# A change to a kernel

A Trainium2 kernel in Tile for eight cores. Each change is traced through the code before it is run; then its result is given, and at the end why.

## The inputs

From the reference program:

~~~python
D_MODEL = 1024
BATCH = 1
SEQ = 512
DEPTH = 1
HEAD_DIM = 64
DSA_HEADS = 8
DSA_LATENT = 128
IDX_HEADS = 8
IDX_DIM = 32
DSA_TOPK_MAX = 256
NSA_HEADS = 8
NSA_KV_HEADS = 2
NSA_GROUP = NSA_HEADS // NSA_KV_HEADS
CMP_LEN = 32
CMP_STRIDE = 16
CMP_HIDDEN = 128
SLC_LEN = 64
SLC_TOPN = 16
WINDOW = 512
FORCE_BONUS = 1e6
Q_BLOCK = 128
D_FF = 4 * D_MODEL
RMS_EPS = 1e-6
NEG_INF = -1e30
WIDTH_A = DSA_HEADS * HEAD_DIM
WIDTH_B = NSA_HEADS * HEAD_DIM
NSA_KV_W = NSA_KV_HEADS * HEAD_DIM
COL_SIZES = (WIDTH_A, DSA_LATENT, IDX_HEADS * IDX_DIM, IDX_DIM, IDX_HEADS,
             WIDTH_B, 6 * NSA_KV_W, 3 * NSA_HEADS, 2 * D_MODEL)
D_IN = WIDTH_A + DSA_LATENT + IDX_HEADS * IDX_DIM + IDX_DIM + IDX_HEADS + WIDTH_B + 6 * NSA_KV_W + 3 * NSA_HEADS + 2 * D_MODEL
kernel_name = "hybrid_dsa_nsa_gated_block"
_drawn_inputs = setup_float32
def setup_float32(seed: int = 0) -> dict:
    key = jax.random.key(0)
    ks = jax.random.split(key, 24)
    f32 = jnp.float32
    L, dh = DEPTH, HEAD_DIM
    def nrm(k, shape, scale):
        return jax.random.normal(k, shape, f32) * scale
    def gain(k, n):
        return 1.0 + 0.05 * jax.random.normal(k, (DEPTH, n), f32)
    return {
        "x": nrm(ks[0], (BATCH, SEQ, D_MODEL), 1.0),
        "g_mix": gain(ks[1], D_MODEL),
        "w_in": nrm(ks[2], (L, D_MODEL, D_IN), D_MODEL ** -0.5),
        "g_q_a": gain(ks[3], dh),
        "g_k_a": gain(ks[4], dh),
        "g_lat_a": gain(ks[5], DSA_LATENT),
        "w_uk_a": nrm(ks[6], (L, DSA_LATENT, dh), DSA_LATENT ** -0.5),
        "w_uv_a": nrm(ks[7], (L, DSA_LATENT, dh), DSA_LATENT ** -0.5),
        "g_q_b": gain(ks[8], dh),
        "g_kc_b": gain(ks[9], dh),
        "g_ks_b": gain(ks[10], dh),
        "g_kw_b": gain(ks[11], dh),
        "pe_cmp_b": nrm(ks[12], (L, CMP_LEN, dh), 0.1),
        "phi_k1_b": nrm(ks[13], (L, CMP_LEN * dh, CMP_HIDDEN), (CMP_LEN * dh) ** -0.5),
        "phi_k2_b": nrm(ks[14], (L, CMP_HIDDEN, dh), CMP_HIDDEN ** -0.5),
        "phi_v1_b": nrm(ks[15], (L, CMP_LEN * dh, CMP_HIDDEN), (CMP_LEN * dh) ** -0.5),
        "phi_v2_b": nrm(ks[16], (L, CMP_HIDDEN, dh), CMP_HIDDEN ** -0.5),
        "w_up_a": nrm(ks[17], (L, WIDTH_A, D_MODEL), WIDTH_A ** -0.5),
        "w_up_b": nrm(ks[18], (L, WIDTH_B, D_MODEL), WIDTH_B ** -0.5),
        "w_out": nrm(ks[19], (L, D_MODEL, D_MODEL), D_MODEL ** -0.5),
        "g_mlp": gain(ks[20], D_MODEL),
        "w_ff1": nrm(ks[21], (L, D_MODEL, D_FF), D_MODEL ** -0.5),
        "w_ff2": nrm(ks[22], (L, D_FF, D_MODEL), D_FF ** -0.5),
    }
def setup_float32(seed=0):
    import zlib
    import numpy as np
    out = dict(_drawn_inputs(seed))
    spreads = {}
    factors = {'g_q_a': 5.941,
     'g_k_a': 7.701,
     'g_lat_a': 3.301,
     'g_q_b': 8.0,
     'g_kc_b': 23.464,
     'g_ks_b': 8.0,
     'g_kw_b': 8.0,
     'pe_cmp_b': 3.113}
    for name, (base, spread) in spreads.items():
        noise = np.random.default_rng([zlib.crc32(name.encode()), seed]).standard_normal(out[name].shape)
        drawn = base * np.exp(spread * noise) if base else spread * noise
        out[name] = __import__('jax').numpy.asarray(drawn.astype(out[name].dtype))
    for name, factor in factors.items():
        out[name] = (out[name] * factor).astype(out[name].dtype)
    return out
def setup_inputs():
    return {k: jnp.asarray(v).astype(jnp.bfloat16) for k, v in setup_float32(0).items()}
~~~

## The kernel

This version passes the check below. Parts that the changes do not touch are left out, as marked.

~~~python
import numpy as np
import ml_dtypes
from contextlib import ExitStack
from concourse import mybir
import concourse.bass as bass
BF = mybir.dt.bfloat16
F16 = mybir.dt.float16
F32 = mybir.dt.float32
ACT = mybir.ActivationFunctionType
ALU = mybir.AluOpType
AX = mybir.AxisListType
NEG = -1e30
EPS = 1e-6
G8 = [list(range(8))]
C8 = ("core_a", "core_b", "hbm")
SYNC = mybir.DependencyInfo(mybir.DependencyClass.Sync, mybir.DependencyReason.DATA)
def input_shard_spec():
    return {
        "w_ff1": (None, None, C8),
        "w_ff2": (None, C8, None),
    }
def _tables():
    bf = ml_dtypes.bfloat16
    p = np.arange(128)
    E = np.zeros((128, 2, 4, 8, 16))
# ... lines 26 to 31 left out
    ones128 = np.full((128, 128), 1 / 128)
    hm = np.zeros((8, 16, 8, 3))
    for h in range(8):
        hm[h, :, h, :] = 1
    U = np.zeros((128, 2, 8, 16))
    for c in range(8):
        U[0:2, 0, c, :] = 2.0 ** -(2 * (c % 4) + c // 4 + 1)
        U[0:2, 1, c, :] = 2.0 ** -(c + 1)
    for i in range(16):
        U[2 + i, :, :, i] = 1
    cbf = np.concatenate([blk64, ones128, hm.reshape(128, 24), U.reshape(128, 256), E.reshape(128, 1024)], 1)
    S = np.zeros((128, 64))
    S[p, p % 64] = 1
    swap = np.zeros((128, 128))
    swap[p, (p + 64) % 128] = 1
    cf = np.concatenate([S, swap, np.eye(128), np.concatenate([S.T, 0 * S.T], 0)], 1)
    corebf = np.zeros((8, 128, 544))
    coref = np.zeros((8, 128, 260))
    srel = np.arange(-384, 128)
    for r in range(8):
        corebf[r, 0, :512] = (srel // 128) * 128
        corebf[r, 1, :512] = srel % 128
        for i in range(16):
            corebf[r, 2 + i, :512] = np.where(srel > 8 * i + r, NEG, 0)
        t = 8 * np.arange(64) + r
        c = np.arange(32)
        bad = (16 * c[None] + 31 > t[:, None]) | (c[None] == 31)
        corebf[r, :64, 512:544] = np.where(bad, NEG, 0)
        for half in range(2):
            s = 256 * half + np.arange(256)
            coref[r, half * 64:half * 64 + 64, :256] = np.where(s[None] > t[:, None], NEG, 0)
        tt = 8 * (16 * np.arange(4)[None, None] + np.arange(16)[None, :, None]) + r
        coref[r, :, 256:260] = np.broadcast_to(tt >= 31, (8, 16, 4)).reshape(128, 4)
    return np.eye(128).astype(bf), cbf.astype(bf), cf.astype(np.float32), corebf.astype(bf), coref.astype(np.float32)
def kernel(tc, ins, outs):
    nc = tc.nc
    V, A, T, SP, PL = nc.vector, nc.scalar, nc.tensor, nc.sync, nc.gpsimd
    pid = nc.partition_id()
    x = ins["x"][0]
    w_in = ins["w_in"][0]
    id_np, cbf_np, cf_np, corebf_np, coref_np = _tables()
    id_d = nc.inline_tensor(id_np, name="id_d")
    cbf_d = nc.inline_tensor(cbf_np, name="cbf_d")
    cf_d = nc.inline_tensor(cf_np, name="cf_d")
    corebf_d = nc.inline_tensor(corebf_np, name="corebf_d")
    coref_d = nc.inline_tensor(coref_np, name="coref_d")
    vb_dram = nc.dram_tensor("vb_all", [64, 8, 256], F16)
    va_dram = nc.dram_tensor("va_all", [64, 8, 128], F16)
    with ExitStack() as es:
        P = es.enter_context(tc.sbuf_pool(name="sb", bufs=1))
        W2 = es.enter_context(tc.sbuf_pool(name="w2", bufs=3))
        psA = es.enter_context(tc.psum_pool(name="psA", bufs=2))
        psS = es.enter_context(tc.psum_pool(name="psS", bufs=3))
        psT = es.enter_context(tc.psum_pool(name="psT", bufs=2))
        psO = es.enter_context(tc.psum_pool(name="psO", bufs=1))
        def bank(pool, shape):
            n = int(np.prod(shape[1:]))
            t = pool.tile([128, 512], F32, tag="b", name="ps")
            ap = t[0:shape[0], 0:n]
            if len(shape) == 3:
                ap = ap.rearrange("p (a b) -> p a b", a=shape[1])
            elif len(shape) == 4:
                ap = ap.rearrange("p (a b c) -> p a b c", a=shape[1], b=shape[2])
            return ap
        es2 = ExitStack()
        pe_ = es2.enter_context(tc.sbuf_pool(name="early", bufs=1))
        early = {"xo", "junk", "widx", "wk4", "wkv", "wqb", "wqbp", "w1", "hT32", "dg", "kI", "acc"}
        WE = es2.enter_context(tc.sbuf_pool(name="we", bufs=2))
        def sb(name, shape, dt=BF, pool=None):
            return (pool or (pe_ if name in early else P)).tile(shape, dt, name=name)
        xo = sb("xo", [64, 1024])
        SP.dma_start(out=xo[:], in_=x.rearrange("(i r) d -> r i d", r=8)[bass.ds(pid, 1)].rearrange("o i d -> (o i) d"))
        ident_t = sb("ident", [128, 128])
        A.dma_start(out=ident_t[:], in_=id_d[:, :])
        gm = sb("gm", [16, 128])
        A.dma_start(out=gm[0:8, :], in_=ins["g_mix"].rearrange("o (k p) -> (o k) p", p=128))
        A.dma_start(out=gm[8:16, :], in_=ins["g_mlp"].rearrange("o (k p) -> (o k) p", p=128))
        cf = sb("cf", [128, 448], F32)
        wsrc = w_in.rearrange("(k p) c -> p k c", p=128)
        widx = sb("widx", [128, 8, 296])
        SP.dma_start(out=widx[:], in_=wsrc[:, :, 640:936])
        SP.dma_start(out=cf[:], in_=cf_d[:, :])
        gv = sb("gv", [16, 128])
        PL.memset(gv[:], 0.0)
        PL.dma_start(out=gv[0:1, :], in_=ins["g_lat_a"][0:1, :])
        for row, nm in ((1, "g_q_a"), (2, "g_k_a"), (3, "g_q_b"), (4, "g_ks_b"), (5, "g_kw_b"), (6, "g_kc_b")):
            PL.dma_start(out=gv[row:row + 1, :].rearrange("o (a b) -> o a b", a=2),
                         in_=ins[nm][0:1, :].unsqueeze(1).to_broadcast([1, 2, 64]))
        coref = sb("coref", [128, 260], F32)
        cbf = sb("cbf", [128, 1560])
        corebf = sb("corebf", [128, 544])
        bulk = []
        keep = {}
        def load(out, in_, after=None):
            d = SP.dma_start(out=out, in_=in_)
            n = 2 if "late" in keep else 3
            if len(bulk) >= n:
                tc.add_manual_dep(d.ins, bulk[-n].ins.name, SYNC, reason="throttle")
            if after is not None:
                tc.add_manual_dep(d.ins, after.ins.name, SYNC, reason="order")
            bulk.append(d)
        wkv = sb("wkv", [128, 8, 792])
        wc = sb("wc", [128, 8, 128])
        wqa = sb("wqa", [128, 8, 512])
        wukv = sb("wukv", [128, 2, 64])
        w1 = sb("w1", [128, 2, 4, 128])
        pe2 = sb("pe2", [4, 2, 64])
        wqb = sb("wqb", [128, 8, 512])
        w2 = sb("w2", [128, 2, 64])
        wgm = sb("wgm", [128, 8, 256])
        wup = sb("wup", [128, 2, 4, 1024])
        load(wkv[:, 0:2, 256:], wsrc[:, 0:2, 1704:2240])
        def loads2(after):
            for k in (2, 4, 6):
                load(wkv[:, k:k + 2, 256:], wsrc[:, k:k + 2, 1704:2240], after)
            SP.dma_start(out=coref[:], in_=coref_d[bass.ds(pid, 1), :, :].rearrange("o p c -> (o p) c"))
            load(cbf[:, 0:536], cbf_d[:, 0:536])
            for k in range(0, 8, 2):
                load(wqb[:, k:k + 2], wsrc[:, k:k + 2, 936:1448])
            load(corebf[:], corebf_d[bass.ds(pid, 1), :, :].rearrange("o p c -> (o p) c"))
            load(cbf[:, 536:1048], cbf_d[:, 536:1048])
            for k in range(0, 8, 4):
                load(wkv[:, k:k + 4, 0:256], wsrc[:, k:k + 4, 1448:1704])
            pesrc = ins["pe_cmp_b"][0].rearrange("(l r) d -> r l d", r=8)[bass.ds(pid, 1)].rearrange("o l d -> (o l) d")
            SP.dma_start(out=pe2[:], in_=pesrc.unsqueeze(1).to_broadcast([4, 2, 64]))
            for kv, nm in enumerate("kv"):
                src = ins["phi_%s1_b" % nm][0].rearrange("(l r d) h -> r d l h", l=4, r=8)[bass.ds(pid, 1)].rearrange("o d l h -> (o d) l h")
                for s in range(2):
                    load(w1[64 * s:64 * s + 64, kv], src)
            load(cbf[:, 1048:], cbf_d[:, 1048:])
            load(wc[:], wsrc[:, :, 512:640])
            SP.dma_start(out=wukv[:, 0], in_=ins["w_uk_a"][0])
            SP.dma_start(out=wukv[:, 1], in_=ins["w_uv_a"][0])
            SP.dma_start(out=w2[:, 0], in_=ins["phi_k2_b"][0])
            SP.dma_start(out=w2[:, 1], in_=ins["phi_v2_b"][0])
            load(wgm[:], wsrc[:, :, bass.ds(pid * 256 + 2240, 256)])
        def loads3():
            for k in range(0, 8, 2):
                load(wqa[:, k:k + 2], wsrc[:, k:k + 2, 0:512])
            srcb = ins["w_up_b"][0].rearrange("(s q d) c -> s d q c", s=2, q=4, d=64)
            for s in range(2):
                load(wup[64 * s:64 * s + 64, 1], srcb[s])
            srca = ins["w_up_a"][0].rearrange("(q p) c -> p q c", q=4)
            for q in range(0, 4, 2):
                load(wup[:, 0, q:q + 2], srca[:, q:q + 2])
        ident = ident_t[:]
        blk64 = cbf[:, 0:128]
        ones128 = cbf[:, 128:256]
        hm = cbf[:, 256:280]
        U = cbf[:, 280:536].rearrange("p (m c) -> p m c", m=2)
        Eg = cbf[:, 536:1048].rearrange("p (g c) -> p g c", g=4)
        Eh = cbf[:, 536:1560].rearrange("p (h g c) -> p h g c", h=2, g=4)
        Sf = cf[:, 0:64]
        swapf = cf[:, 64:192]
        identf = cf[:, 192:320]
        dupf = cf[0:64, 320:448]
        Tpos = corebf[:, 0:512]
        cmask = corebf[0:64, 512:543]
        caus0 = coref[:, 0:256]
        rowv = coref[:, 256:260]
        kIall = sb("kIall", [128, 8, 2, 64])
        KT = sb("KT", [128, 8, 2, 64], F16)
        KTa = sb("KTa", [128, 8, 64], F16)
        zall = sb("zall", [128, 8, 124], F16)
        hall = sb("hall", [128, 8, 8, 64], F16)
        gall = sb("gall", [128, 8, 2, 64])
        xall = [sb("xall%d" % i, [128, 8, 8, 32]) for i in range(2)]
# ... lines 199 to 204 left out
        cc = es.enter_context(tc.collective(
            replica_groups=G8,
            shared_outs=[kIall[:], KT[:], zall[:], hall[:], gall[:], xall[0][:], xall[1][:], xres[0][:], xres[1][:], r2all[:],
                         fall[0][:], fall1[0][:], fall1[1][:], yall[0][:], yall1[0][:], yall1[1][:], vb_dram[:, :, :], va_dram[:, :, :], KTa[:]],
            sems=19))
        sems = iter(cc.sems)
        def gather(dst, src, pat, rearr=False):
            s = next(sems)
            kw = {"rearrange" if rearr else "repeat": pat}
            inc = cc.remote_dma_broadcast_einops(dst, src, remote_sem=s, **kw)
            cc.wait_inc(s, inc, acquire=[dst])
        A2A = "R p S f -> S p R f"
# ... lines 217 to 228 left out
        for nm in "ab":
            qbd[nm] = sb("bh" + nm, [128, 4, 2, 4, 16], F16)
            PL.memset(qbd[nm][:], 0.0)
        gps = bank(psT, [128, 16])
        T.matmul(gps, lhsT=gm[:], rhs=ident[0:16, 0:16], start=True, stop=True)
        xps = bank(psT, [128, 8, 64])
        for k in range(8):
            T.matmul(xps[:, k, :], lhsT=xo[:, 128 * k:128 * k + 128], rhs=ident[0:64, 0:64], start=True, stop=True)
        junk = sb("junk", [64, 1024])
        ss = sb("ss", [64, 1], F32)
        A.activation(out=junk[:], in_=xo[:], func=ACT.Square, accum_out=ss[:])
        gT = sb("gT", [128, 16], F32)
        V.tensor_copy(gT[:], gps)
        hT32 = sb("hT32", [128, 8, 64], F32)
        V.tensor_tensor(out=hT32[:], in0=xps, in1=gT[:, 0:8].unsqueeze(2).to_broadcast([128, 8, 64]), op=ALU.mult)
        rr = sb("rr", [64, 1], F32)
        A.activation(out=rr[:], in_=ss[:], func=ACT.Ln, scale=1.0 / 1024, bias=epst[0:64, :])
        A.activation(out=rr[:], in_=rr[:], func=ACT.Exp, scale=-0.5)
        hhi = sb("hhi", [128, 8, 64])
        A.copy(hhi[:], hT32[:])
        dg = sb("dg", [64, 64], F32)
        V.tensor_scalar(out=dg[:], in0=ident[0:64, 0:64], scalar1=rr[:], scalar2=None, op0=ALU.mult)
        wk4 = sb("wk4", [128, 8, 4, 32])
        V.tensor_copy(wk4[:], widx[:, :, 256:288].unsqueeze(2).to_broadcast([128, 8, 4, 32]))
        rps = bank(psA, [128, 64])
        T.matmul(rps, lhsT=onesf[0:64, :], rhs=dg[:], start=True, stop=True)
        R = sb("R", [128, 64], F32)
        hlo = sb("hlo", [128, 8, 64])
        V.tensor_tensor(out=hlo[:], in0=hT32[:], in1=hhi[:], op=ALU.subtract)
        V.tensor_copy(R[:], rps)
        xT = sb("xT", [128, 8, 64])
        A.copy(xT[:], xps)
        def proj(out, lhs, hs=None):
            hs = hs or (hhi, hlo)
            n = 8 * len(hs)
            i = 0
            for h in hs:
                for k in range(8):
                    T.matmul(out, lhsT=lhs(k), rhs=h[:, k, :], start=(i == 0), stop=(i == n - 1))
                    i += 1
        def proj_tok(out, rhs, hs):
            n = 8 * len(hs)
            i = 0
            for h in hs:
                for k in range(8):
                    T.matmul(out, lhsT=h[:, k, :], rhs=rhs(k), start=(i == 0), stop=(i == n - 1))
                    i += 1
        def rstd(out, ps):
            A.activation(out=out, in_=ps, func=ACT.Ln, bias=epst[:])
            A.activation(out=out, in_=out, func=ACT.Exp, scale=-0.5)
        def sigm(out, e, in_, scale):
            A.activation(out=e, in_=in_, func=ACT.Exp, scale=-scale)
            PL.tensor_scalar(out=e, in0=e, scalar1=1e18, scalar2=None, op0=ALU.min)
            A.activation(out=e, in_=e, func=ACT.Ln, bias=onet[0:e.shape[0], :])
            A.activation(out=out, in_=e, func=ACT.Exp, scale=-1.0)
# ... lines 284 to 287 left out
        kI = sb("kI", [128, 64], F32)
        V.tensor_tensor(out=kI[:], in0=kps, in1=R[:], op=ALU.mult)
# ... lines 290 to 294 left out
        def warm(n, rhs):
            wb = bank(psT, [128, 512])
            for _ in range(n):
                T.matmul(wb, lhsT=ident, rhs=rhs, start=True, stop=True)
# ... lines 299 to 311 left out
        hr = sb("hr", [128, 8, 64], F16)
        PL.tensor_tensor(out=hr[:], in0=hT32[:], in1=R[:].unsqueeze(1).to_broadcast([128, 8, 64]), op=ALU.mult)
        acc = sb("acc", [128, 512], F32)
        for pr in range(4):
# ... lines 316 to 327 left out
            rl = WE.tile([128, 512], F32, tag="rl", name="rl")
# ... lines 329 to 336 left out
        for j, (a, b) in enumerate(((2, 1), (4, 3), (5, 3), (6, 3))):
            PL.tensor_scalar(out=kg[:, j:j + 1], in0=gvT[:, a:a + 1], scalar1=gvT[:, b:b + 1], scalar2=0.125,
                             op0=ALU.mult, op1=ALU.mult)
        KTo = sb("KTo", [128, 2, 64], F16)
        KTao = sb("KTao", [128, 64], F16)
        Co = sb("Co", [128, 2, 64], F16)
        Vo = sb("Vo", [64, 384], F16)
        sqk = sb("sqk", [128, 3, 64])
        rk = sb("rk", [128, 3, 64], F32)
        HR = (hr,)
        wqbp = sb("wqbp", [128, 8, 4, 2, 64])
        wq2 = wqb[:].rearrange("p k (s q d) -> p s k q d", s=2, q=4)
        def perm(k):
            for h in range(2):
                (PL if h and k < 6 else V).tensor_copy(wqbp[:, k:k + 2, :, h, :], wq2[:, h, k:k + 2])
        perm(0)
        swp = bank(psA, [128, 2, 64])
        proj(swp[:, 0, :], lambda k: wkv[:, k, 256:384], HR)
        proj(swp[:, 1, :], lambda k: wkv[:, k, 512:640], HR)
        A.activation(out=sqk[:, 1:3], in_=swp, func=ACT.Square)
        sps = bank(psS, [128, 256])
        for half in range(2):
            T.matmul(sps[64 * half:64 * half + 64, :], lhsT=Sf, rhs=acc[:, 256 * half:256 * half + 256], start=True, stop=True)
        sc = sb("sc", [128, 256], F32)
        V.tensor_tensor(out=sc[:], in0=sps, in1=caus0, op=ALU.add)
        m8 = sb("m8", [128, 128], F32)
        wk = sb("wk", [128, 256], F32)
        tkq = []
        for rd in range(16):
            tkq.append(lambda rd=rd: V.max(out=m8[:, 8 * rd:8 * rd + 8], in_=(sc if rd == 0 else wk)[:]))
            if rd < 15:
                tkq.append(lambda rd=rd: V.match_replace(out=wk[:], in_to_replace=m8[:, 8 * rd:8 * rd + 8],
                                                         in_values=(sc if rd == 0 else wk)[:], imm_value=-3e38))
        def tk(n):
            for _ in range(n):
                if tkq:
                    tkq.pop(0)()
        def merge(sc):
            tps = bank(psT, [128, 128])
            T.matmul(tps, lhsT=swapf, rhs=m8[:], start=True, stop=True)
            tm = sb("tm", [128, 128], F32)
            V.tensor_tensor(out=tm[:], in0=m8[:], in1=tps[:, ::-1], op=ALU.max)
            thr = sb("thr", [128, 1], F32)
            V.tensor_reduce(out=thr[:], in_=tm[:], axis=AX.X, op=ALU.min)
            mneg = sb("mneg", [128, 256])
            V.tensor_scalar(out=mneg[:], in0=sc[:], scalar1=thr[:], scalar2=NEG, op0=ALU.is_lt, op1=ALU.mult)
            return mneg
        rq = {nm: sb("rq" + nm, [128, 4, 64], F32) for nm in "ab"}
        def q1(nm, ps):
            sq = sb("sq" + nm, [128, 4, 64])
            A.activation(out=sq[:], in_=ps, func=ACT.Square)
            return sq
        def q2(nm, sq):
            ps = bank(psT, [128, 4, 64])
            T.matmul(ps, lhsT=blk64, rhs=sq[:], start=True, stop=True)
            rstd(rq[nm][:], ps)
        def q3(nm, ps):
            for s in range(2):
                sl = slice(64 * s, 64 * s + 64)
                V.tensor_tensor(out=qbd[nm][sl, :, s], in0=ps[sl].rearrange("p q (g i) -> p g q i", g=4),
                                in1=rq[nm][sl].rearrange("p q (g i) -> p g q i", g=4), op=ALU.mult)
        vsp = bank(psA, [64, 2, 128])
        proj_tok(vsp, lambda k: wkv[:, k, 256:768].rearrange("p (a b) -> p a b", b=128)[:, 1::2, :], HR)
        k2 = bank(psT, [128, 2, 64])
        T.matmul(k2, lhsT=blk64, rhs=sqk[:, 1:3], start=True, stop=True)
        rstd(rk[:, 1:3], k2)
        tk(1)
        perm(2)
        tk(1)
        perm(4)
        perm(6)
        for j in (1, 2):
            V.scalar_tensor_tensor(out=KTo[:, j - 1], in0=swp[:, j - 1], scalar=kg[:, j:j + 1], in1=rk[:, j], op0=ALU.mult, op1=ALU.mult)
        gather(KT[:], KTo[:], "R p a f -> S p R a f")
        A.copy(Vo[:, 128:384].rearrange("p (a b) -> p a b", a=2), vsp)
        gather(vb_dram[:, :, :], Vo[:, 128:384], "R p f -> S p R f")
        tk(1)
        gbp = bank(psT, [64, 24])
        proj_tok(gbp, lambda k: wkv[:, k, 768:792], HR)
        gbs = sb("gbs", [64, 24])
        A.copy(gbs[:], gbp)
        qbps = bank(psO, [128, 4, 64])
        for q in range(4):
            proj(qbps[:, q, :], lambda k: wqbp[:, k, q].rearrange("p s d -> p (s d)"), HR)
        cmp_ps = bank(psA, [128, 2, 64])
        for j in range(2):
            proj(cmp_ps[:, j, :], lambda k: wkv[:, k, 128 * j:128 * j + 128], HR)
        tk(2)
        sqb = q1("b", qbps)
        A.copy(Co[:], cmp_ps)
        pep = bank(psT, [128, 4])
        T.matmul(pep, lhsT=pe2[:].rearrange("p b d -> p (b d)"), rhs=ident[0:4, 0:4], start=True, stop=True)
        peT = sb("peT", [128, 4])
        A.copy(peT[:], pep)
        q2("b", sqb)
        zo = sb("zo", [128, 2, 2, 31], F16)
        zps = []
        for s in range(2):
            zp = bank(psS, [128, 2, 31])
            sl = slice(64 * s, 64 * s + 64)
            for kv in range(2):
                for l in range(4):
                    T.matmul(zp[:, kv], lhsT=w1[sl, kv, l, :], rhs=Co[sl, kv, l:l + 61:2], start=(l == 0), stop=(l == 3))
            zps.append(zp)
        bps = bank(psT, [128, 2])
        for kv in range(2):
            for l in range(4):
                T.matmul(bps[:, kv:kv + 1], lhsT=w1[0:64, kv, l, :], rhs=peT[0:64, l:l + 1], start=(l == 0), stop=(l == 3))
        bia = sb("bia", [128, 2], F32)
        A.copy(bia[:], bps)
        gep = bank(psT, [128, 4, 24])
        for g in range(4):
            T.matmul(gep[:, g, :], lhsT=Eg[0:64, g, :], rhs=gbs[:], start=True, stop=True)
        tk(3)
        q3("b", qbps)
        for s in range(2):
            V.tensor_tensor(out=zo[:, :, s], in0=zps[s], in1=bia[:].unsqueeze(2).to_broadcast([128, 2, 31]), op=ALU.add)
        gather(zall[:], zo[:].rearrange("p a b c -> p (a b c)"), "R p f -> S p R f")
        gather(hall[:], hr[:], "R p k f -> S p R k f")
        es2.close()
        late = es.enter_context(tc.sbuf_pool(name="late", bufs=1, reuse_waits="tile"))
        Vt = sb("Vt", [128, 4, 384], F16)
        SP.dma_start(out=Vt[:, :, 128:384], in_=vb_dram[:, :, :].rearrange("(j i) r f -> (i r) j f", j=4))
        loads3()
        gm1 = sb("gm1", [128, 4, 24], F32)
        V.tensor_tensor(out=gm1[:], in0=gep, in1=hm.unsqueeze(1).to_broadcast([128, 4, 24]), op=ALU.mult)
        gs = sb("gs", [128, 4, 3], F32)
        V.tensor_reduce(out=gs[:], in_=gm1[:].rearrange("p g (h m) -> p g m h", m=3), axis=AX.X, op=ALU.add)
        gate = sb("gate", [128, 4, 3], F32)
        gse = sb("gse", [128, 4, 3], F32)
        sigm(gate[:], gse[:], gs[:], 1.0)
        qa, qb = qbd["a"], qbd["b"]
        ca = {}
        def lat1():
            wuk2 = sb("wuk2", [128, 2, 64])
            PL.tensor_copy(wuk2[:], wukv[:, 0].unsqueeze(1).to_broadcast([128, 2, 64]))
            cps = bank(psS, [128, 64])
            proj(cps, lambda k: wc[:, k, :], HR)
            pc = sb("pc", [128, 64], F32)
            V.tensor_copy(pc[:], cps)
            sqc = sb("sqc", [128, 64])
            PL.tensor_tensor(out=sqc[:], in0=pc[:], in1=pc[:], op=ALU.mult)
            ca.update(wuk2=wuk2, pc=pc, sqc=sqc)
        def lat2():
            c2 = bank(psS, [128, 64])
            T.matmul(c2, lhsT=ones128, rhs=ca["sqc"][:], start=True, stop=True)
            rc = sb("rc", [128, 64], F32)
            rstd(rc[:], c2)
            ca["rc"] = rc
        def lat2b():
            chi = sb("chi", [128, 64], F16)
            V.scalar_tensor_tensor(out=chi[:], in0=ca["pc"][:], scalar=gvT[:, 0:1], in1=ca["rc"][:], op0=ALU.mult, op1=ALU.mult)
            ca["chi"] = chi
        def lat3():
            kap = bank(psS, [128, 64])
            T.matmul(kap, lhsT=ca["wuk2"][:].rearrange("p a b -> p (a b)"), rhs=ca["chi"][:], start=True, stop=True)
            pka = sb("pka", [128, 64], F32)
            A.copy(pka[:], kap)
            PL.tensor_tensor(out=sqk[:, 0], in0=pka[:], in1=pka[:], op=ALU.mult)
            ca["pka"] = pka
            vap = bank(psS, [64, 128])
            T.matmul(vap, lhsT=ca["chi"][:], rhs=wukv[:, 1].unsqueeze(1).to_broadcast([128, 2, 64]), start=True, stop=True)
            A.copy(Vo[:, 0:128], vap)
            gather(va_dram[:, :, :], Vo[:, 0:128], "R p f -> S p R f")
        def lat4():
            k2a = bank(psS, [128, 64])
            T.matmul(k2a, lhsT=blk64, rhs=sqk[:, 0], start=True, stop=True)
            rstd(rk[:, 0], k2a)
        def lat4b():
            V.scalar_tensor_tensor(out=KTao[:], in0=ca["pka"][:], scalar=kg[:, 0:1], in1=rk[:, 0], op0=ALU.mult, op1=ALU.mult)
            gather(KTa[:], KTao[:], "R p f -> S p R f")
        def qa1():
            qaps = bank(psS, [128, 4, 64])
            for q in range(4):
                proj(qaps[:, q, :], lambda k: wqa[:, k, 128 * q:128 * q + 128], HR)
            ca["qa"] = sb("qas", [128, 4, 64], F32)
            A.copy(ca["qa"][:], qaps)
            ca["sqa"] = q1("a", qaps)
        def qa2():
            q2("a", ca["sqa"])
        def qa3():
            q3("a", ca["qa"][:])
        oT = sb("oT", [128, 2, 4, 64], F16)
        def qg(b, g):
            return b[:, g].rearrange("p s q i -> p (s q i)")
        def compressed1():
            cs = bank(psT, [128, 4, 32])
            for g in range(4):
                o = cs[:, g, 0:31]
                T.matmul(o, lhsT=qg(qb, g), rhs=keep["kc"][:], start=True, stop=False)
                T.matmul(o, lhsT=Eg[0:64, g, :], rhs=cmask, start=False, stop=True)
            cm = sb("cm", [128, 4], F32)
            V.tensor_reduce(out=cm[:], in_=cs[:, :, 0:31], axis=AX.X, op=ALU.max, negate=True)
            ce = sb("ce", [128, 4, 31], F32)
            csum = sb("csum", [128, 4], F32)
            keep["cp"] = (cm, ce, csum, cs)
        def compressed2():
            cm, ce, csum, cs = keep["cp"]
            for g in range(4):
                A.activation(out=ce[:, g], in_=cs[:, g, 0:31], func=ACT.Exp, bias=cm[:, g:g + 1], accum_out=csum[:, g:g + 1])
        def compressed2b():
            cm, ce, csum, cs = keep["cp"]
            V.reciprocal(csum[:], csum[:])
            cw = sb("cw", [128, 4], F32)
            V.tensor_tensor(out=cw[:], in0=csum[:], in1=gate[:, :, 0], op=ALU.mult)
            V.tensor_tensor(out=cw[:], in0=cw[:], in1=rowv, op=ALU.mult)
            cp = sb("cp", [128, 4, 31], F16)
            V.tensor_tensor(out=cp[:], in0=ce[:], in1=cw[:].unsqueeze(2).to_broadcast([128, 4, 31]), op=ALU.mult)
            keep["p"] = cp
        def compressed3(Ob):
            cp = keep["p"]
            ctp = bank(psT, [31, 4, 128])
            for g in range(4):
                T.matmul(ctp[:, g], lhsT=cp[:, g], rhs=ident, start=True, stop=True)
            cpt = sb("cpt", [31, 4, 128], F16)
            A.copy(cpt[:], ctp)
            keep["cpt"] = cpt
        def compressed4(Ob):
            cpt = keep["cpt"]
            T.matmul(Ob, lhsT=keep["vc"][:].rearrange("p a b -> p (a b)"), rhs=cpt[:], start=False, stop=True, skip_group_check=True)
        def scores(q, mi, g, s, stop):
            s3 = s.rearrange("p (i r) -> p i r", r=8)
            k = KT[:, :, mi - 1, 0:16 * (g + 1)] if mi else KTa[:, :, 0:16 * (g + 1)]
            T.matmul(s, lhsT=U[:, min(mi, 1)], rhs=Tpos[:, 384 - 128 * g:512], start=True, stop=False, skip_group_check=True)
            T.matmul(s3, lhsT=qg(q, g), rhs=k.rearrange("p r i -> p i r"), start=False, stop=stop, skip_group_check=True)
        def soft1(s, g, W2=W2):
            n = 128 * (g + 1)
            nm = W2.tile([128, 1], F32, tag="nm", name="nm")
            V.tensor_reduce(out=nm[:], in_=s, axis=AX.X, op=ALU.max, negate=True)
            pt = W2.tile([128, 512], F16, tag="pt", name="pt")
            sm = W2.tile([128, 1], F32, tag="sm", name="sm")
            A.activation(out=pt[:, 0:n], in_=s, func=ACT.Exp, bias=nm[:], accum_out=sm[:])
            return pt, sm
        def soft2(sm, g, gidx, W2=W2):
            rs = W2.tile([128, 1], F32, tag="rs", name="rs")
            V.reciprocal(rs[:], sm[:])
            dw = W2.tile([128, 128], F16, tag="dw", name="dw")
            if gidx is None:
                V.tensor_scalar(out=dw[:], in0=ident, scalar1=rs[:], scalar2=None, op0=ALU.mult)
            else:
                PL.tensor_scalar(out=dw[:], in0=ident, scalar1=rs[:], scalar2=gate[:, g, gidx:gidx + 1], op0=ALU.mult, op1=ALU.mult)
            return dw
        def transp(pt, dw, g, PT, eng, pool=psT):
            tp = bank(pool, [128, g + 1, 128])
            for j in range(g + 1):
                T.matmul(tp[:, j], lhsT=pt[:, 128 * j:128 * j + 128], rhs=dw[:], start=True, stop=True)
            eng(PT[:, 0:g + 1, g, :], tp)
        PTs = {mi: sb("PT%d" % mi, [128, 4, 4, 128], F16) for mi in (1, 2)}
        PTs[0] = PTs[1]
        def attend_b(units, O, pre, extra):
            st = []
            n = len(units)
            for u in range(n + 2):
                if u >= 2:
                    mi, g, pt, sm, dw = st[u - 2]
                    transp(pt, dw, g, PTs[mi], A.copy)
                if 1 <= u <= n:
                    mi, g, pt, sm, _ = st[u - 1]
                    st[u - 1] = (mi, g, pt, sm, soft2(sm, g, mi))
                if u < n:
                    mi, g = units[u]
                    s = bank(psS, [128, 128 * (g + 1)])
                    scores(qb, mi, g, s, True)
                    st.append((mi, g) + soft1(s, g) + (None,))
                if u >= 2 and st[u - 2][1] == 0:
                    mi = st[u - 2][0]
                    for j in range(4):
                        T.matmul(O[:, j:4], lhsT=Vt[:, j, 128 * mi:128 * mi + 128], rhs=PTs[mi][:, j, j:4, :],
                                 start=(mi == 1 and j == 0), stop=(j == 3), skip_group_check=True)
                for f in pre.get(u, ()):
                    f()
                tk(3)
                for f in extra.get(u, ()):
                    f()
        def dsa_scores():
            ts = []
            for g in range(4):
                s = bank(psS if g else psA, [128, 128 * (g + 1)])
                scores(qa, 0, g, s, False)
                ts.append(s)
            return ts
        W4 = es.enter_context(tc.sbuf_pool(name="w4", bufs=4))
        st = {}
        def dsa_soft1(g):
            st[g] = soft1(keep["ts"][g], g, W4)
        def dsa_mask():
            sel = keep["mneg"]
            for g in (3, 2, 1, 0):
                n = 128 * (g + 1)
                for half in range(2):
                    lo, hi = 256 * half, min(256 * half + 256, n)
                    if hi > lo:
                        T.matmul(keep["ts"][g][:, lo:hi], lhsT=Eh[:, half, g, :], rhs=sel[:, 0:hi - lo],
                                 start=False, stop=(hi == n), skip_group_check=True)
        def dsa_tr(g, dws, eng, pool):
            transp(st[g][0], dws[g], g, PTs[0], eng, pool)
        def pv(O, g):
            for j in range(g + 1):
                T.matmul(O[:, g], lhsT=Vt[:, j, 0:128], rhs=PTs[0][:, j, g, :], start=(j == 0), stop=(j == g), skip_group_check=True)
        def heads(O, g, cp_):
            for s in range(2):
                sl = slice(64 * s, 64 * s + 64)
                cp_(oT[sl, 0, :, 16 * g:16 * g + 16], O[sl, g, 64 * s:64 * s + 64].rearrange("p (q i) -> p q i", q=4))
        def out_heads(m, O, cps_):
            for s in range(2):
                sl = slice(64 * s, 64 * s + 64)
                cps_[s](oT[sl, m].rearrange("p q (g i) -> p g q i", g=4),
                        O[sl, :, 64 * s:64 * s + 64].rearrange("p g (q i) -> p g q i", q=4))
        Ob = bank(psO, [128, 4, 128])
        z, zz = (sb(n, [128, 124], F32) for n in ("z", "zz"))
        ge = sb("ge", [128, 2, 62], F16)
        def za():
            zp = bank(psS, [128, 124])
            for r in range(8):
                T.matmul(zp, lhsT=ident, rhs=zall[:, r, :], start=(r == 0), stop=(r == 7))
            A.copy(z[:], zp)
            A.activation(out=zz[:], in_=zp, func=ACT.Square)
            PL.tensor_scalar(out=zz[:], in0=zz[:], scalar1=0.044715, scalar2=1.0, op0=ALU.mult, op1=ALU.add)
            PL.tensor_tensor(out=zz[:], in0=zz[:], in1=z[:], op=ALU.mult)
        def zb():
            A.activation(out=zz[:], in_=zz[:], func=ACT.Exp, scale=-2 * 0.7978845608028654)
            PL.tensor_scalar(out=zz[:], in0=zz[:], scalar1=1e18, scalar2=1.0, op0=ALU.min, op1=ALU.add)
        def zc():
            V.reciprocal(zz[:], zz[:])
            V.tensor_tensor(out=ge[:].rearrange("p a b -> p (a b)"), in0=zz[:], in1=z[:], op=ALU.mult)
        pkc = sb("pkc", [128, 31], F32)
        sqkc = sb("sqkc", [128, 31])
        def kc1():
            kcp = bank(psT, [128, 31])
            for s in range(2):
                T.matmul(kcp[64 * s:64 * s + 64], lhsT=w2[:, 0], rhs=ge[:, 0, 31 * s:31 * s + 31], start=True, stop=True)
            vcp = bank(psT, [31, 2, 64])
            for s in range(2):
                T.matmul(vcp[:, s], lhsT=ge[:, 1, 31 * s:31 * s + 31], rhs=w2[:, 1], start=True, stop=True)
            A.copy(pkc[:], kcp)
            A.activation(out=sqkc[:], in_=pkc[:], func=ACT.Square)
            vc = sb("vc", [31, 2, 64], F16)
            A.copy(vc[:], vcp)
            keep["vc"] = vc
        def kc2():
            kp = bank(psT, [128, 31])
            T.matmul(kp, lhsT=blk64, rhs=sqkc[:], start=True, stop=True)
            rkc = sb("rkc", [128, 31], F32)
            rstd(rkc[:], kp)
            keep["rkc"] = rkc
        def table():
            nc.scalar.preload_act_table_set("exp_and_others")
        def kc3():
            rkc = keep["rkc"]
            kch = sb("kch", [128, 31], F16)
            V.scalar_tensor_tensor(out=kch[:], in0=pkc[:], scalar=kg[:, 3:4], in1=rkc[:], op0=ALU.mult, op1=ALU.mult)
            keep["kc"] = kch
        sg = sb("sg", [128, 8, 2, 64])
        th = [sb("th%d" % e, [128, 8, 64], F32, pool=late) for e in range(2)]
        gps_ = []
        th = [sb("th%d" % e, [128, 8, 64], F32, pool=late) for e in range(2)]
        def gates(lo):
            for n in range(lo, lo + 4):
                e, k = n // 8, n % 8
                if k == 0:
                    gps_.append(bank(psA, [128, 8, 64]))
                T.matmul(gps_[e], lhsT=wgm[:, k, 128 * e:128 * e + 128], rhs=hall[:, :, k, :], start=(k == 0), stop=(k == 7))
        def tanhs():
            for e in range(2):
                A.activation(out=th[e][:], in_=gps_[e], func=ACT.Tanh, scale=0.5)
        def sgs():
            for e in range(2):
                V.tensor_scalar(out=sg[:, :, e, :], in0=th[e][:], scalar1=1.0, scalar2=None, op0=ALU.add)
            gather(gall[:].rearrange("p r e i -> p r (e i)"), sg[:].rearrange("p r e i -> p r (e i)"), A2A, rearr=True)
        def dts():
            keep["ts"] = dsa_scores()
        def mrg():
            tk(31)
            keep["mneg"] = merge(sc)
        def g4(n):
            return lambda: gates(4 * n)
        attend_b([(mi, g) for mi in (1, 2) for g in (3, 2, 1, 0)], Ob,
                 {2: [lat2b]},
                 {0: [lat1], 1: [lat2, za], 2: [lat3, zb], 3: [lat4, zc, g4(0)], 4: [lat4b, kc1, g4(1)], 5: [qa1, kc2, g4(2)],
                  6: [qa2, table, kc3, g4(3)], 7: [qa3, compressed1, compressed2, tanhs, mrg, sgs],
                  8: [dts, dsa_mask, compressed2b, lambda: [dsa_soft1(g) for g in (3, 2, 1, 0)]]})
        SP.dma_start(out=Vt[:, :, 0:128], in_=va_dram[:, :, :].rearrange("(j i) r f -> (i r) j f", j=4))
        keep["late"] = 1
        wout = sb("wout", [128, 8, 1024], pool=late)
        for k in range(0, 8, 2):
            load(wout[:, k:k + 2], ins["w_out"][0].rearrange("(k p) c -> p k c", p=128)[:, k:k + 2])
        wf1 = sb("wf1", [128, 8, 512], pool=late)
        for k in range(0, 8, 4):
            load(wf1[:, k:k + 4], ins["w_ff1"][0].rearrange("(k p) c -> p k c", p=128)[:, k:k + 4])
        wf2 = sb("wf2", [128, 4, 1024], pool=late)
        for k in range(0, 4, 2):
            load(wf2[:, k:k + 2], ins["w_ff2"][0].rearrange("(k p) c -> p k c", p=128)[:, k:k + 2])
        def up(j, pool):
            ps = bank(pool, [128, 8, 64])
            for cb in range(8):
                for q in range(4):
                    T.matmul(ps[:, cb, :], lhsT=wup[:, j, q, 128 * cb:128 * cb + 128], rhs=oT[:, j, q, :], start=(q == 0), stop=(q == 3))
            return ps
        gatesT = gall[:].rearrange("p (j r) e i -> p j (r e) i", j=2)
        mb = sb("mb", [128, 8, 64], F32, pool=late)
        ma = th[0]
        mo = sb("mo", [128, 8, 64])
        Oa = bank(psA, [128, 4, 128])
        compressed3(Ob)
        dws = {g: soft2(st[g][1], g, None, W4) for g in (3, 2, 1, 0)}
        dsa_tr(3, dws, A.copy, psT)
        compressed4(Ob)
        dsa_tr(2, dws, V.tensor_copy, psS)
        dsa_tr(1, dws, A.copy, psS)
        dsa_tr(0, dws, V.tensor_copy, psS)
        out_heads(1, Ob, (A.copy, V.tensor_copy))
        for g in (3, 2, 1, 0):
            pv(Oa, g)
        for g in (3, 2, 1, 0):
            heads(Oa, g, V.tensor_copy if g % 2 else A.copy)
        upb = up(1, psO)
        V.tensor_tensor(out=mb[:], in0=gatesT[:, 1], in1=upb, op=ALU.mult)
        upa = up(0, psA)
        for c in range(2):
            cs_ = slice(4 * c, 4 * c + 4)
            V.tensor_tensor(out=ma[:, cs_], in0=gatesT[:, 0, cs_], in1=upa[:, cs_], op=ALU.mult)
            V.tensor_tensor(out=mo[:, cs_], in0=ma[:, cs_], in1=mb[:, cs_], op=ALU.add)
        op = bank(psO, [128, 8, 64])
        for ob in range(8):
# ... lines 761 to 766 left out
        for h in range(2):
            ts_ = slice(32 * h, 32 * h + 32)
            V.scalar_tensor_tensor(out=xb[:, h], in0=op[:, :, ts_], scalar=0.5, in1=xT[:, :, ts_], op0=ALU.mult, op1=ALU.add)
            gather(xall[h][:], xb[:, h], "R p k f -> S p R k f")
        warm(2, wout[:, 0, 0:512])
        x1sq = sb("x1sq", [128, 2, 8, 32], pool=late)
        A.activation(out=x1sq[:], in_=xb[:], func=ACT.Square)
        s1p = bank(psT, [128, 2, 32])
        for k in range(8):
            T.matmul(s1p, lhsT=ones128, rhs=x1sq[:, :, k, :], start=(k == 0), stop=(k == 7))
        r2o = sb("r2o", [128, 2, 32], F32)
        V.tensor_scalar(out=r2o[:], in0=s1p, scalar1=0.125, scalar2=EPS, op0=ALU.mult, op1=ALU.add)
        V.reciprocal(r2o[:], r2o[:])
        gather(r2all[:], r2o[:].rearrange("p a b -> p (a b)"), "R p f -> S p R f")
        warm(2, wout[:, 0, 0:512])
        for h in range(2):
            ts_ = slice(32 * h, 32 * h + 32)
            V.scalar_tensor_tensor(out=x1[:, h], in0=op[:, :, ts_], scalar=0.5, in1=xT[:, :, ts_], op0=ALU.mult, op1=ALU.add)
            gather(xres[h][:], x1[:, h], A2A, rearr=True)
        uT = [sb("uT%d" % th, [128, 4, 256], pool=late) for th in range(2)]
        def ff1(th, f):
            fp = bank(psA, [128, 8, 32])
            for k in range(8):
                T.matmul(fp, lhsT=wf1[:, k, 128 * f:128 * f + 128], rhs=xall[th][:, :, k, :], start=(k == 0), stop=(k == 7))
            ur = W2.tile([128, 8, 32], F32, tag="ur", name="ur")
            A.activation(out=ur[:], in_=fp, func=ACT.Relu)
            us = W2.tile([128, 8, 32], F32, tag="us", name="us")
            V.tensor_tensor(out=us[:], in0=ur[:], in1=r2all[:, :, 32 * th:32 * th + 32], op=ALU.mult)
            V.tensor_tensor(out=uT[th][:, f].rearrange("p (b a) -> p a b", a=8), in0=us[:], in1=ur[:], op=ALU.mult)
        fo = [sb("fo%d" % th, [128, 8, 256], pool=late) for th in range(2)]
        def ff2(th, lo, hi):
            n = hi - lo
            m = 2
            for d2 in range(8 // m):
                dp = bank(psS, [128, m, n])
                for e in range(m):
                    d = m * d2 + e
                    for f in range(4):
                        T.matmul(dp[:, e], lhsT=wf2[:, f, 128 * d:128 * d + 128], rhs=uT[th][:, f, lo:hi],
                                 start=(f == 0), stop=(f == 3))
                (A.copy if d2 % 2 else V.tensor_copy)(fo[th][:, m * d2:m * d2 + m, lo:hi], dp)
        def residual(th):
            ps = bank(psO, [128, 2, 128])
            xn = sb("xn%d" % th, [128, 32, 8], F32, pool=late)
            PL.tensor_copy(xn[:], xres[th][:].rearrange("p a b -> p b a"))
            for j in range(2):
                T.transpose(ps[:, j], xn[:, 16 * j:16 * j + 16].rearrange("p a b -> p (a b)"), identf)
            t = sb("x1t%d" % th, [128, 2, 128], F32, pool=late)
            A.copy(t[:], ps)
            return t
        def finish(th, js, src, dstall):
            n = len(js)
            yp = bank(psT, [128, n, 128])
            for e in range(n):
                for r in range(8):
                    T.matmul(yp[:, e], lhsT=src[:, r, 128 * e:128 * e + 128], rhs=ident, start=(r == 0), stop=(r == 7))
            y = sb("y%d%d" % (th, js[0]), [128, n, 128])
            V.tensor_tensor(out=y[:], in0=yp, in1=x1t[th][:, js[0]:js[0] + n], op=ALU.add)
            gather(dstall, y[:], "R p j f -> S p j R f")
            for e, j in enumerate(js):
                lo = 256 * th + 128 * j
                SP.dma_start(out=outs[0][0][lo:lo + 128, :], in_=dstall[:, e].rearrange("p a b -> p (a b)"))
# ... lines 829 to 844 left out
~~~

## The check

Each version is built for the chip and then run in the instruction-level simulator with its race detector on. The run must end, and the outputs must be finite and agree with the reference within bounds. A version can fail by a data race, a semaphore race, a deadlock, NaN or inf, wrong values, a read of memory that it has not written, or a refusal by the build. The simulator fills memory that was never written with NaN and refuses most reads of bytes that still belong to an earlier tile. Tile gives a tile its slot at its first write; tiles of one tag take their slots in the order in which the code first writes them, while other ready work may be reordered; a deadlock over slots is found when the kernel is built. The race detector takes semaphore waits and drains, with what follows from them, as order. Queue order serves between TensorE's matmuls and transposes, except in the row-tile case below; on another engine it does not order a compute instruction's write after an earlier compute instruction's read, whatever the distance. It also counts as data races, when nothing orders them, two engines on one PSUM bank and 32-partition quadrant, reads included; two matmuls from different row tiles of one tiling mode into one bank and quadrant; and two Pool instructions in which different Q7 cores both read or both write the same 16 partitions, the cores being counted from each operand's start partition. A wait on an engine's compute instruction covers its earlier compute instructions. Most reads of SBUF or PSUM bytes last written under another tensor's name are refused, padding included.

## Change 1, to the kernel above

~~~diff
--- before.py
+++ after.py
@@ -95,7 +95,7 @@
             return ap
         es2 = ExitStack()
         pe_ = es2.enter_context(tc.sbuf_pool(name="early", bufs=1))
-        early = {"xo", "junk", "widx", "wk4", "wkv", "wqb", "wqbp", "w1", "hT32", "dg", "kI", "acc"}
+        early = {"xo", "junk", "widx", "wk4", "wkv", "wqb", "wqbp", "hT32", "dg", "kI", "acc"}
         WE = es2.enter_context(tc.sbuf_pool(name="we", bufs=2))
         def sb(name, shape, dt=BF, pool=None):
             return (pool or (pe_ if name in early else P)).tile(shape, dt, name=name)
@@ -122,8 +122,10 @@
         corebf = sb("corebf", [128, 544])
         bulk = []
         keep = {}
-        def load(out, in_, after=None):
+        def load(out, in_, after=None, small=False):
             d = SP.dma_start(out=out, in_=in_)
+            if small:
+                return
             n = 2 if "late" in keep else 3
             if len(bulk) >= n:
                 tc.add_manual_dep(d.ins, bulk[-n].ins.name, SYNC, reason="throttle")
@@ -148,8 +150,8 @@
             load(cbf[:, 0:536], cbf_d[:, 0:536])
             for k in range(0, 8, 2):
                 load(wqb[:, k:k + 2], wsrc[:, k:k + 2, 936:1448])
-            load(corebf[:], corebf_d[bass.ds(pid, 1), :, :].rearrange("o p c -> (o p) c"))
-            load(cbf[:, 536:1048], cbf_d[:, 536:1048])
+            load(corebf[:], corebf_d[bass.ds(pid, 1), :, :].rearrange("o p c -> (o p) c"), small=True)
+            load(cbf[:, 536:1048], cbf_d[:, 536:1048], small=True)
             for k in range(0, 8, 4):
                 load(wkv[:, k:k + 4, 0:256], wsrc[:, k:k + 4, 1448:1704])
             pesrc = ins["pe_cmp_b"][0].rearrange("(l r) d -> r l d", r=8)[bass.ds(pid, 1)].rearrange("o l d -> (o l) d")
@@ -157,7 +159,7 @@
             for kv, nm in enumerate("kv"):
                 src = ins["phi_%s1_b" % nm][0].rearrange("(l r d) h -> r d l h", l=4, r=8)[bass.ds(pid, 1)].rearrange("o d l h -> (o d) l h")
                 for s in range(2):
-                    load(w1[64 * s:64 * s + 64, kv], src)
+                    load(w1[64 * s:64 * s + 64, kv], src, small=True)
             load(cbf[:, 1048:], cbf_d[:, 1048:])
             load(wc[:], wsrc[:, :, 512:640])
             SP.dma_start(out=wukv[:, 0], in_=ins["w_uk_a"][0])
@@ -418,53 +420,53 @@
         qbps = bank(psO, [128, 4, 64])
         for q in range(4):
             proj(qbps[:, q, :], lambda k: wqbp[:, k, q].rearrange("p s d -> p (s d)"), HR)
+        tk(2)
+        sqb = q1("b", qbps)
+        q2("b", sqb)
+        gep = bank(psT, [128, 4, 24])
+        for g in range(4):
+            T.matmul(gep[:, g, :], lhsT=Eg[0:64, g, :], rhs=gbs[:], start=True, stop=True)
+        gm1 = sb("gm1", [128, 4, 24], F32)
+        V.tensor_tensor(out=gm1[:], in0=gep, in1=hm.unsqueeze(1).to_broadcast([128, 4, 24]), op=ALU.mult)
+        gs = sb("gs", [128, 4, 3], F32)
+        V.tensor_reduce(out=gs[:], in_=gm1[:].rearrange("p g (h m) -> p g m h", m=3), axis=AX.X, op=ALU.add)
         cmp_ps = bank(psA, [128, 2, 64])
         for j in range(2):
             proj(cmp_ps[:, j, :], lambda k: wkv[:, k, 128 * j:128 * j + 128], HR)
-        tk(2)
-        sqb = q1("b", qbps)
-        A.copy(Co[:], cmp_ps)
         pep = bank(psT, [128, 4])
         T.matmul(pep, lhsT=pe2[:].rearrange("p b d -> p (b d)"), rhs=ident[0:4, 0:4], start=True, stop=True)
         peT = sb("peT", [128, 4])
-        A.copy(peT[:], pep)
-        q2("b", sqb)
+        tk(2)
+        q3("b", qbps)
+        gate = sb("gate", [128, 4, 3], F32)
+        gse = sb("gse", [128, 4, 3], F32)
+        sigm(gate[:], gse[:], gs[:], 1.0)
         zo = sb("zo", [128, 2, 2, 31], F16)
-        zps = []
-        for s in range(2):
-            zp = bank(psS, [128, 2, 31])
-            sl = slice(64 * s, 64 * s + 64)
+        bia = sb("bia", [128, 2], F32)
+        def zmm():
+            zb_ = bank(psS, [128, 126])
+            zp = zb_[:, 0:124].rearrange("p (a s c) -> p a s c", a=2, s=2)
+            for s in range(2):
+                sl = slice(64 * s, 64 * s + 64)
+                for kv in range(2):
+                    for l in range(4):
+                        T.matmul(zp[:, kv, s], lhsT=w1[sl, kv, l, :], rhs=Co[sl, kv, l:l + 61:2], start=(l == 0), stop=(l == 3))
+            bps = zb_[:, 124:126]
             for kv in range(2):
                 for l in range(4):
-                    T.matmul(zp[:, kv], lhsT=w1[sl, kv, l, :], rhs=Co[sl, kv, l:l + 61:2], start=(l == 0), stop=(l == 3))
-            zps.append(zp)
-        bps = bank(psT, [128, 2])
-        for kv in range(2):
-            for l in range(4):
-                T.matmul(bps[:, kv:kv + 1], lhsT=w1[0:64, kv, l, :], rhs=peT[0:64, l:l + 1], start=(l == 0), stop=(l == 3))
-        bia = sb("bia", [128, 2], F32)
-        A.copy(bia[:], bps)
-        gep = bank(psT, [128, 4, 24])
-        for g in range(4):
-            T.matmul(gep[:, g, :], lhsT=Eg[0:64, g, :], rhs=gbs[:], start=True, stop=True)
-        tk(3)
-        q3("b", qbps)
-        for s in range(2):
-            V.tensor_tensor(out=zo[:, :, s], in0=zps[s], in1=bia[:].unsqueeze(2).to_broadcast([128, 2, 31]), op=ALU.add)
-        gather(zall[:], zo[:].rearrange("p a b c -> p (a b c)"), "R p f -> S p R f")
-        gather(hall[:], hr[:], "R p k f -> S p R k f")
+                    T.matmul(bps[:, kv:kv + 1], lhsT=w1[0:64, kv, l, :], rhs=peT[0:64, l:l + 1], start=(l == 0), stop=(l == 3))
+            V.tensor_copy(bia[:], bps)
+            V.tensor_tensor(out=zo[:].rearrange("p a s c -> p a (s c)"), in0=zb_[:, 0:124].rearrange("p (a c) -> p a c", a=2),
+                            in1=bia[:].unsqueeze(2).to_broadcast([128, 2, 62]), op=ALU.add)
+            gather(zall[:], zo[:].rearrange("p a b c -> p (a b c)"), "R p f -> S p R f")
+            gather(hall[:], hr[:], "R p k f -> S p R k f")
+        A.copy(Co[:], cmp_ps)
+        A.copy(peT[:], pep)
         es2.close()
         late = es.enter_context(tc.sbuf_pool(name="late", bufs=1, reuse_waits="tile"))
         Vt = sb("Vt", [128, 4, 384], F16)
         SP.dma_start(out=Vt[:, :, 128:384], in_=vb_dram[:, :, :].rearrange("(j i) r f -> (i r) j f", j=4))
         loads3()
-        gm1 = sb("gm1", [128, 4, 24], F32)
-        V.tensor_tensor(out=gm1[:], in0=gep, in1=hm.unsqueeze(1).to_broadcast([128, 4, 24]), op=ALU.mult)
-        gs = sb("gs", [128, 4, 3], F32)
-        V.tensor_reduce(out=gs[:], in_=gm1[:].rearrange("p g (h m) -> p g m h", m=3), axis=AX.X, op=ALU.add)
-        gate = sb("gate", [128, 4, 3], F32)
-        gse = sb("gse", [128, 4, 3], F32)
-        sigm(gate[:], gse[:], gs[:], 1.0)
         qa, qb = qbd["a"], qbd["b"]
         ca = {}
         def lat1():
@@ -712,8 +714,8 @@
             return lambda: gates(4 * n)
         attend_b([(mi, g) for mi in (1, 2) for g in (3, 2, 1, 0)], Ob,
                  {2: [lat2b]},
-                 {0: [lat1], 1: [lat2, za], 2: [lat3, zb], 3: [lat4, zc, g4(0)], 4: [lat4b, kc1, g4(1)], 5: [qa1, kc2, g4(2)],
-                  6: [qa2, table, kc3, g4(3)], 7: [qa3, compressed1, compressed2, tanhs, mrg, sgs],
+                 {0: [lat1], 1: [lat2, zmm], 2: [lat3, za], 3: [lat4, zb, g4(0)], 4: [lat4b, zc, g4(1)], 5: [qa1, kc1, g4(2)],
+                  6: [qa2, kc2, table, g4(3)], 7: [qa3, kc3, compressed1, compressed2, tanhs, mrg, sgs],
                   8: [dts, dsa_mask, compressed2b, lambda: [dsa_soft1(g) for g in (3, 2, 1, 0)]]})
         SP.dma_start(out=Vt[:, :, 0:128], in_=va_dram[:, :, :].rearrange("(j i) r f -> (i r) j f", j=4))
         keep["late"] = 1
~~~

### Trace

1. Hunks in order.
   - `early` loses `"w1"`, so `w1` [128,2,4,128] bf16 (2048 bytes per partition) moves to pool `P`.
   - `load` gains `small`; with it set, the DMA joins neither the throttle nor `bulk`.
   - `corebf`, `cbf[:, 536:1048]` and four `w1` loads become small.
   - `q1`, `q2`, `gep`, `gm1` and `gs` move ahead of `cmp_ps`; `q3`, `gate` and `sigm` move ahead of `es2.close()`.
   - The compression matmuls, `bps`, `bia`, `zo` and the gathers of `zall` and `hall` move into `zmm`, with one psS bank `zb_` [128,126] in place of two psS banks and one psT bank.
   - `A.copy(Co...)` and `A.copy(peT...)` stay before `es2.close()`.
   - The `attend_b` schedule puts `zmm` at u=1 and moves `za`, `zb`, `zc`, `kc1`, `kc2`, `kc3` one trip later.

2. Does the late read of `w1` find its bytes? `zmm` runs at u=1, after `es2.close()`. `w1` is now in `P`, which stays open. `Co`, `peT`, `pe2`, `hr`, `zo` and `bia` are not in `early` either, so they also live in `P`. The two copies that feed `zmm` are written before the close, and `w1` is written in full by `w1[64 * s:64 * s + 64, kv]` for kv 0,1 and s 0,1. This closes.

3. Space: `w1` adds 2048 bytes to `P` and takes as much from `early`, whose area `late` reuses. Part of the allocations are left out, so the total cannot be formed; the growth is small.

4. Does the `small` path drop an order that correctness needs? The removed edges only carry `reason="throttle"`. Data order for `corebf`, `cbf` and `w1` comes from Tile's tracking of tile accesses, which stays. No caller uses the return value of `load`. The later `bulk[-n]` index reads earlier entries, and `len(bulk) >= n` guards it. Nothing is lost.

5. psT slots (bufs 2) around the moved block: `gbp` is read by `A.copy(gbs...)`, `q2`'s bank by `rstd`, `gep` by `gm1`, and `pep` by `A.copy(peT...)`. The first two writes reuse slots whose readers are already written. `pep` needs a free slot, and that of `q2`'s bank is released after the Ln of `rstd`, which depends only on `sqb`. There is no cycle. In psA, `cmp_ps` follows `swp` and `vsp`; `swp` is read by the KTo operations earlier. psO: `qbps` is read by `q1` and `q3`, and `Ob` comes afterwards. `hm` and `Eg` lie in `cbf`, loaded earlier in code order. No deadlock shows.

6. Shapes in `zmm`. `zb_[:, 0:124]` viewed (a s c) with a=2, s=2 gives c=31. `zp[:, kv, s]` is [128,31], at columns 62·kv + 31·s: (kv,s) = (0,0) starts at 0, (0,1) at 31, (1,0) at 62, (1,1) at 93. `bps` is columns 124 and 125. `Co[sl, kv, l:l + 61:2]` gives 31 elements, for l=3 ending at index 63. The add reads [128,2,62] from PSUM with `bia` [128,2,62] from SBUF: one PSUM input, legal for VectorE. `zo` seen as "p a (s c)" matches the old layout [kv, s, c]. Values agree.

7. Accumulation flags inside one bank. Each group of four runs l=0 with start, then l=1..3, and is finished before the next start. The next start clears bits in the whole bank, but by the Trainium skill (PSUM page) it does not clear data. Closed groups keep their sums, so the flags alone do no harm.

8. Are the eight matmuls of s=0 and the eight of s=1 ordered in this one bank? The operands:
   - s=0: `lhsT=w1[0:64, kv, l, :]`, `rhs=Co[0:64, ...]`: contraction of 64 rows from partition 0, row tile 0 of the 64-row mode.
   - s=1: `lhsT=w1[64:128, ...]`, `rhs=Co[64:128, ...]`: 64 rows from partition 64, row tile 64 of the same mode.
   - Both outputs span 128 partitions, hence all four quadrants, of the same `zb_` bank.

   First trip: (s,kv,l) = (0,0,0) writes columns 0..30 from row tile 0. Middle: (0,1,3) writes 62..92 from row tile 0, and the very next matmul (1,0,0) writes 31..61 from row tile 64. Last: (1,1,3) writes 93..123 from row tile 64, and then `bps` with `w1[0:64]` writes columns 124 and 125 from row tile 0 again.

   Disjoint columns do not help: the conflict is by bank and quadrant.

9. Could anything order (0,1,3) before (1,0,0)? Between them in `zmm` there is no reader, no other engine's write to the bank, and no manual dependency. Both are TensorE instructions, and Tile gives two of those in one bank queue order only, which does not suffice across row tiles. Operands differ only in halves of `Co` and `w1`; `Co` is one `A.copy`, so a wait on it is met by the s=0 matmul already and puts no order on matmul completion. A possible wait on a `w1` load for s=1 concerns a DMA, not the earlier matmuls. The Trainium skill (PSUM page) states that different row tiles may not access one bank at the same time and that software must synchronise them; it measured error 1004 or silently wrong sums. The fault stands.

10. Correction test: did the old code share the bank too? It called `zp = bank(psS, [128, 2, 31])` inside the loop over `s`, so s=0 and s=1 had separate live banks (`zps` held both), and `bps` a third in psT. The merge removes exactly that separation.

11. Other row-sliced places, briefly: `gep` uses only `Eg[0:64]`, one row tile. `compressed1` mixes K=128 with K=64, different modes, and is unchanged. `sps` and `kcp` split output partitions, so they use different quadrants.

12. The remaining schedule: `za` at u=2 follows the `zall` gather at u=1. `zb` at 3, `zc` at 4, `kc1` at 5 and `kc2` at 6 follow in turn; `kc3` at 7 precedes `compressed1` there. `table` comes after the Ln of `kc2`. The gather calls keep their order: `zall`, `hall`, then `va_dram` in `lat3` at u=2. The psS and psT slots in these trips are read soon after being written. All close.

13. Weighing: one fault is found, on every schedule, since both row tiles write `zb_` back to back with no wait between them. It is met at u=1, before outputs exist, and no build check seen in the printed lines refuses it. Forecast: the race detector reports a PSUM conflict between the s=0 and s=1 matmuls in `zmm`.

Verdict before the run: it fails with a data race (chance of passing: 4 in 100).

### Result

The version failed with a data race.

~~~text
concourse.bass_interp.WorkerRaceCondition: Worker process crashed during simulation: 1 (exit code 1), 2 (exit code 1), 3 (exit code 1), 4 (exit code 1), 5 (exit code 1), 7 (exit code 1), 8 (exit code 1)
Worker 1 raised bass_rust.PsumBankConflict: PSUM bank conflict (core 0): PE WRITE(ps_630) and the earlier PE WRITE(ps_630) both use PSUM bank 4, partitions 0-31, and nothing orders them: the earlier instruction is PE instruction #392 and engine PE is only synchronized with PE instructions through #370. PSUM collision: two Tensor Engine matmuls from different row tiles (stationary operands at SBUF partitions 0 and 64, tiling mode 64x128) write the same PSUM bank quadrant (partitions 0-127 and 0-127) without ordering. The PE array runs different row tiles of one tiling mode concurrently; on trn2 [cut]
Prior Instruction I-638 :  PE Matmult out=[dt.float32@ps_630_set+62:[[512, 128], [1, 31]]] in=[dt.float16@Co_394_set+67:[[128, 64], [2, 31]], dt.bfloat16@w1_152_set+896:[[1024, 64], [1, 128]]] start_tensor_calc=False stop_tensor_calc=True tile_size=(64, 128) tile_position=(0, 0) ldweights=False  layer=timed_kernel
Current Instruction I-639 :  PE Matmult out=[dt.float32@ps_630_set+31:[[512, 128], [1, 31]]] in=[dt.float16@Co_394_set+8192:[[128, 64], [2, 31]], dt.bfloat16@w1_152_set+65536:[[1024, 64], [1, 128]]] start_tensor_calc=True stop_tensor_calc=False tile_size=(64, 128) tile_position=(64, 0) ldweights=False  layer=timed_kernel
Prior Instruction Traceback:
File "kernel.py", line 715, in kernel
attend_b([(mi, g) for mi in (1, 2) for g in (3, 2, 1, 0)], Ob,
File "kernel.py", line 612, in attend_b
f()
File "kernel.py", line 453, in zmm
T.matmul(zp[:, kv, s], lhsT=w1[sl, kv, l, :], rhs=Co[sl, kv, l:l + 61:2], start=(l == 0), stop=(l == 3))
Current Instruc
~~~

## Trying a fix

Steps 8 and 9 found it. I-638 is (0,1,3), `ps_630` offset 62, tile_position (0, 0); I-639 is (1,0,0), offset 31, tile_position (64, 0). Both use bank 4, with PE synchronized only through #370. Each `s` needs its own bank; `bps` may share the first.

~~~diff
--- before.py
+++ after.py
@@ -445,18 +445,22 @@
         bia = sb("bia", [128, 2], F32)
         def zmm():
-            zb_ = bank(psS, [128, 126])
-            zp = zb_[:, 0:124].rearrange("p (a s c) -> p a s c", a=2, s=2)
+            zbs = []
+            zps = []
             for s in range(2):
+                zbk = bank(psS, [128, 64])
+                zp = zbk[:, 0:62].rearrange("p (a c) -> p a c", a=2)
+                zbs.append(zbk)
+                zps.append(zp)
                 sl = slice(64 * s, 64 * s + 64)
                 for kv in range(2):
                     for l in range(4):
-                        T.matmul(zp[:, kv, s], lhsT=w1[sl, kv, l, :], rhs=Co[sl, kv, l:l + 61:2], start=(l == 0), stop=(l == 3))
-            bps = zb_[:, 124:126]
+                        T.matmul(zp[:, kv], lhsT=w1[sl, kv, l, :], rhs=Co[sl, kv, l:l + 61:2], start=(l == 0), stop=(l == 3))
+            bps = zbs[0][:, 62:64]
             for kv in range(2):
                 for l in range(4):
                     T.matmul(bps[:, kv:kv + 1], lhsT=w1[0:64, kv, l, :], rhs=peT[0:64, l:l + 1], start=(l == 0), stop=(l == 3))
             V.tensor_copy(bia[:], bps)
-            V.tensor_tensor(out=zo[:].rearrange("p a s c -> p a (s c)"), in0=zb_[:, 0:124].rearrange("p (a c) -> p a c", a=2),
-                            in1=bia[:].unsqueeze(2).to_broadcast([128, 2, 62]), op=ALU.add)
+            for s in range(2):
+                V.tensor_tensor(out=zo[:, :, s], in0=zps[s], in1=bia[:].unsqueeze(2).to_broadcast([128, 2, 31]), op=ALU.add)
             gather(zall[:], zo[:].rearrange("p a b c -> p (a b c)"), "R p f -> S p R f")
             gather(hall[:], hr[:], "R p k f -> S p R k f")
~~~

The bank of s=0 and `bps` now sees only row tile 0, and the bank of s=1 only row tile 64. The new cost is one more psS tile in `zmm`: two live of three slots, while the earlier tiles already have their readers written, so no slot cycle forms. SBUF is unchanged, and the build already passed. What remains is a fault later in the moved schedule that the early stop hid; steps 5 and 12 found none, so passing is likely. Chance of passing: 86 in 100.

The patched version passed the check.

The pass confirms that one bank per `s` cures the fault; it adds no order between the two row tiles. The try's words that each `s` needs its own bank are stricter than the rule: matmuls of the two row tiles may also share a bank when a wait orders them. It also bears out the forecast on slots: two live `zmm` tiles fit in psS. It gives up the single `zb_` bank and the single add; the move into `zmm` and the saved psT bank stay. The patched version was not run on a chip. The printed code shows no other place to mend.

## Why change 1 failed

The rule comes from the message and the Trainium skill's PSUM page: two TensorE writes from different row tiles of one tiling mode must not meet unordered in one bank and quadrant. Before the change, separate live psS tiles for the two values of `s` protected these lines.

A chip would be harmed: the PSUM page measured error 1004 at four or more fp32 columns per matmul; the reported pair writes 31 each.

The trace in hindsight. The forecast was right, and steps 8 and 9 decided it.

Step 1 is false on one point: it says that `q3` moves ahead of `es2.close()`, but the kernel before the change already calls `q3("b", qbps)` before `es2.close()`. Of the three named there, only `gate` and `sigm` cross the close; `q3` moves ahead of the compression matmuls. The slip has no bearing on the verdict.

Step 3 left the space total open; that this version reached simulation shows that it fitted. The patched version keeps the later schedule of step 12, and its pass bears that step out.

To carry over. When a change merges PSUM tiles, compare the start partitions of the stationary operands of all matmuls that write the merged bank. Different row tiles of one tiling mode that write the same quadrant of it need an order between them; disjoint columns and queue order do not serve.
